# A change to a kernel

A Trainium2 kernel in Tile for eight cores. Each change is traced through the code before it is run; then its result is given, and at the end why.

## The inputs

From the reference program:

~~~python
D_MODEL = 1024
BATCH = 1
SEQ = 128
DEPTH = 1
DEC_BATCH = 1
DEC_SEQ = 1024
PAST_LEN = 128
GRID_W = 64
CHUNK = 128
D_G = 1024
G_HEADS = 8
G_DIM = D_G // G_HEADS
D_RNN = 1024
LRU_HEADS = 16
LRU_DIM = D_RNN // LRU_HEADS
CONV_W = 4
CONV_PAD_L = 2
LRU_C = 8.0
D_FF = 4 * D_MODEL
N_MOD = 6
EPS = 1e-6
SPLITS = [D_G, 2 * D_G, 2 * D_G + D_RNN, 2 * D_G + 2 * D_RNN, 2 * D_G + 2 * D_RNN + D_MODEL]
IN_COLS = 2 * D_G + 2 * D_RNN + 2 * D_MODEL
kernel_name = "hybrid_gmlp_rglru_diffusion_step"
_drawn_inputs = setup_float32
def setup_float32(seed: int = 0) -> dict:
    key = jax.random.key(0)
    ks = jax.random.split(key, 32)
    nrm = lambda k, s, sc: jax.random.normal(k, s, jnp.float32) * sc
    p_lam = jax.random.uniform(ks[20], (DEPTH, 2, D_RNN), jnp.float32, 0.9, 0.999)
    return {
        'x_prompt': nrm(ks[0], (BATCH, SEQ, D_MODEL), 1.0),
        'x_sample': nrm(ks[1], (DEC_BATCH, DEC_SEQ, D_MODEL), 1.0),
        'state_lru': nrm(ks[2], (DEC_BATCH, DEPTH, 2, D_RNN), 0.5),
        'c': nrm(ks[3], (DEC_BATCH, D_MODEL), 1.0),
        'c_ctx': nrm(ks[4], (D_MODEL,), 1.0),
        'w_ada': nrm(ks[5], (DEPTH, D_MODEL, N_MOD * D_MODEL), 0.5 * D_MODEL ** -0.5),
        'b_ada': nrm(ks[6], (DEPTH, N_MOD * D_MODEL), 0.01),
        'g_pre_mix': 1.0 + nrm(ks[7], (DEPTH, D_MODEL), 0.05),
        'g_post_mix': 1.0 + nrm(ks[8], (DEPTH, D_MODEL), 0.05),
        'g_pre_mlp': 1.0 + nrm(ks[9], (DEPTH, D_MODEL), 0.05),
        'g_post_mlp': 1.0 + nrm(ks[10], (DEPTH, D_MODEL), 0.05),
        'w_in': nrm(ks[11], (DEPTH, D_MODEL, IN_COLS), D_MODEL ** -0.5),
        'g_sgu': 1.0 + nrm(ks[12], (DEPTH, D_G), 0.05),
        'w_sp': nrm(ks[13], (DEPTH, G_HEADS, CHUNK, CHUNK), CHUNK ** -0.5),
        'b_sp': 1.0 + nrm(ks[14], (DEPTH, G_HEADS, CHUNK), 0.05),
        'conv_w': nrm(ks[15], (DEPTH, CONV_W, D_RNN), CONV_W ** -0.5),
        'conv_b': nrm(ks[16], (DEPTH, D_RNN), 0.01),
        'w_ra': nrm(ks[17], (DEPTH, 2, LRU_HEADS, LRU_DIM, LRU_DIM), LRU_DIM ** -0.5),
        'b_ra': nrm(ks[18], (DEPTH, 2, D_RNN), 0.1),
        'w_ri': nrm(ks[19], (DEPTH, 2, LRU_HEADS, LRU_DIM, LRU_DIM), LRU_DIM ** -0.5),
        'b_ri': nrm(ks[21], (DEPTH, 2, D_RNN), 0.1),
        'lam': jnp.log(p_lam) - jnp.log1p(-p_lam),
        'w_br_g': nrm(ks[22], (DEPTH, D_G, D_MODEL), D_G ** -0.5),
        'w_br_r': nrm(ks[23], (DEPTH, D_RNN, D_MODEL), D_RNN ** -0.5),
        'w_out': nrm(ks[24], (DEPTH, D_MODEL, D_MODEL), D_MODEL ** -0.5),
        'w_ff1': nrm(ks[25], (DEPTH, D_MODEL, D_FF), D_MODEL ** -0.5),
        'w_ff2': nrm(ks[26], (DEPTH, D_FF, D_MODEL), D_FF ** -0.5),
    }
def setup_float32(seed=0):
    import zlib
    import numpy as np
    out = dict(_drawn_inputs(seed))
    spreads = {}
    factors = {'state_lru': 7.429,
     'g_post_mix': 4.33,
     'g_pre_mlp': 3.628,
     'g_post_mlp': 4.108,
     'g_sgu': 7.947,
     'b_sp': 8.0,
     'b_ra': 2.868}
    for name, (base, spread) in spreads.items():
        noise = np.random.default_rng([zlib.crc32(name.encode()), seed]).standard_normal(out[name].shape)
        drawn = base * np.exp(spread * noise) if base else spread * noise
        out[name] = __import__('jax').numpy.asarray(drawn.astype(out[name].dtype))
    for name, factor in factors.items():
        out[name] = (out[name] * factor).astype(out[name].dtype)
    return out
def setup_inputs():
    return {k: jnp.asarray(v).astype(jnp.bfloat16) for k, v in setup_float32(0).items()}
~~~

## The kernel

This version passes the check below.

~~~python
from contextlib import ExitStack
from concourse import mybir, bass
from concourse.libnrt import PhysicalAddress, get_dma_mask_from_physical, logical_to_physical_core_id
from concourse.masks import make_identity
BF = mybir.dt.bfloat16
F32 = mybir.dt.float32
AF = mybir.ActivationFunctionType
OP = mybir.AluOpType
ET = mybir.EngineType
AX = ("core_a", "core_b", "hbm")
EPS = 1e-6
def input_shard_spec():
    return {
        "x_prompt": (None, AX, None),
        "x_sample": (None, AX, None),
        "c": (None, AX),
        "c_ctx": (AX,),
        "w_ada": (None, AX, None),
        "state_lru": (None, None, None, AX),
        "g_sgu": (None, AX),
        "w_sp": (None, AX, None, None),
        "b_sp": (None, AX, None),
        "conv_w": (None, None, AX),
        "conv_b": (None, AX),
        "w_ra": (None, None, AX, None, None),
        "b_ra": (None, None, AX),
        "w_ri": (None, None, AX, None, None),
        "b_ri": (None, None, AX),
        "lam": (None, None, AX),
        "w_ff1": (None, None, "hbm"),
        "w_ff2": (None, "hbm", None),
    }
def kernel(tc, ins, outs):
    nc = tc.nc
    P = 128
    NO = 144
    NH = (64, 80)
    HL = ((0, 64), (64, 144))
    FL = ((0, 96), (96, 144))
    SYNC = mybir.DependencyInfo(mybir.DependencyClass.Sync, mybir.DependencyReason.DATA)
    xp, xsamp = ins["x_prompt"][0], ins["x_sample"][0]
    out_p, out_s, out_st = outs[0][0], outs[1][0], outs[2][0, 0]
    with ExitStack() as es:
        cst = es.enter_context(tc.sbuf_pool(name="cst", bufs=1))
        big = es.enter_context(tc.sbuf_pool(name="big", bufs=1))
        ps = es.enter_context(tc.psum_pool(name="ps", bufs=1))
        def zbank(dt=F32, name="zb"):
            return ps.tile([P, 512 if dt == F32 else 1024], dt, name=name, tag="z", bufs=6)
        def sbank(shape, dt=F32, name="sbk"):
            return ps.tile(shape, dt, name=name, tag="s", bufs=2)
        xh = big.tile([P, 4, 8, 2 * NO], BF, name="xh", tag="xt")
        ss_all = cst.tile([P, 8, 9], F32, name="ss_all")
        ag_all = cst.tile([P, 8, 2, NO], BF, name="ag_all")
        yg_all = cst.tile([P, 8, NO], BF, name="yg_all")
        yr_all = cst.tile([P, 8, NO], BF, name="yr_all")
        h2p = [cst.tile([P, 8, n], BF, name=f"h2p{i}") for i, n in enumerate(NH)]
        fr = [cst.tile([P, 8, hi - lo], BF, name=f"fr{i}") for i, (lo, hi) in enumerate(FL)]
        st_all = cst.tile([2, 8, P], BF, name="st_all")
        tok_all = cst.tile([P, 8, 1], F32, name="tok_all")
        wbr2 = [big.tile([P, 8, 1024], BF, name=f"wb{i}") for i in range(2)]
        wbg, wbr = wbr2
        mod1_all = wbr[:, :, 0:64].bitcast(F32)
        mod2_all = wbr[:, :, 64:192].bitcast(F32)
        cc = es.enter_context(tc.collective(
            replica_groups=[list(range(8))], sems=19,
            shared_outs=[t[:] for t in (xh, ss_all, ag_all, yg_all, yr_all, *h2p, *fr, st_all, tok_all,
                                        *wbr2)]))
        sems = list(cc.sems)
        es.enter_context(tc.manual_schedule(engines={ET.PE, ET.Activation, ET.DVE, ET.Pool, ET.SP}))
        def allgather(dst, src, sem, pat="R p f -> S p R f"):
            inc = cc.remote_dma_broadcast_einops(dst[:], src[:], remote_sem=sem, repeat=pat)
            cc.wait_inc(sem, inc, acquire=[dst[:]])
        def alltoall(dst, src, sem, pat="R p S f -> S p R f"):
            inc = cc.remote_dma_broadcast_einops(dst[:], src[:], remote_sem=sem, rearrange=pat)
            cc.wait_inc(sem, inc, acquire=[dst[:]])
        def arms():
            for arm in tc.SwitchCoreId([ET.Pool], n=128):
                me = arm.logical % 8
                def target(r):
                    pd = logical_to_physical_core_id(arm.logical - me + r, arm.node_id_4 & 1, trn_type="TRN2")
                    pa = PhysicalAddress.from_phys(pd)
                    return dict(pid=pa.pnc, routing_id=pa.rid, dma_engine_mask=get_dma_mask_from_physical(arm.pa.phys, pd))
                yield me, target
        def to_partner(dst, src, sem):
            for me, target in arms():
                cc.remote_dma(dst[:], src, remote_sem=sem, **target(me ^ 1))
            cc.wait_inc(sem, 16, acquire=[dst[:]])
        chain = []
        def bigload(out, in_, depth=3, after=None):
            d = nc.sync.dma_start(out=out, in_=in_)
            if len(chain) >= depth:
                tc.add_manual_dep(d.ins, chain[-depth].ins.name, SYNC, reason="load depth")
            if after is not None:
                tc.add_manual_dep(d.ins, after.ins.name, SYNC, reason="leave the queues to the exchange")
            chain.append(d)
        U, V, XR, GR, GA, GB = range(6)
        rvb = cst.tile([56, P], BF, name="rvb")
        rv2 = cst.tile([13, P], BF, name="rv2")
        rv3 = cst.tile([24, P], BF, name="rv3", tag="rvb")
        cT = cst.tile([P, 2], BF, name="cT")
        wada = ins["w_ada"][0]
        ada1 = [big.tile([P, 1024], BF, name=f"ada1{m}", tag=f"w{6 + m}") for m in range(2)]
        xo_row = big.tile([P, 1024], BF, name="xo_row", tag="th2")
        xo_pr = big.tile([P, P], BF, name="xo_pr", tag="th3")
        with nc.allow_non_contiguous_dma("one value per partition"):
            nc.scalar.dma_start(out=cT[:, 0:1], in_=ins["c"].rearrange("o p -> p o"))
            nc.sync.dma_start(out=xo_row[:], in_=xsamp)
            nc.sync.dma_start(out=cT[:, 1:2], in_=ins["c_ctx"].rearrange("(p o) -> p o", o=1))
        nc.scalar.dma_start(out=xo_pr[:], in_=xp.rearrange("r (k p) -> (r k) p", p=P))
        nc.sync.dma_start(out=ada1[0][:], in_=wada[:, 0:1024])
        wsrc = ins["w_in"][0].rearrange("(k p) n -> p k n", p=P)
        win = [big.tile([P, 8, P], BF, name=f"win{m}", tag=f"w{m}") for m in range(6)]
        def load_w(m, after=None):
            bigload(win[m][:], wsrc[:, :, bass.ds(pid * 128 + m * 1024, 128)], after=after)
        nc.sync.dma_start(out=ada1[1][:], in_=wada[:, 1024:2048])
        pid = nc.sync.partition_id()
        load_w(XR)
        nc.sync.dma_start(out=rvb[0:48, :], in_=ins["b_ada"][0].rearrange("(k p) -> k p", p=P))
        nc.sync.dma_start(out=rvb[48:56, :], in_=ins["g_pre_mix"][0].rearrange("(k p) -> k p", p=P))
        nc.sync.dma_start(out=rv2[0:4, :], in_=ins["conv_w"][0])
        nc.sync.dma_start(out=rv2[4:5, :], in_=ins["conv_b"][:, :])
        nc.sync.dma_start(out=rv2[5:7, :], in_=ins["b_ra"][0])
        nc.sync.dma_start(out=rv2[7:9, :], in_=ins["b_ri"][0])
        ada2 = big.tile([P, 4096], BF, name="ada2", tag="ada2")
        def load_br(t, nm):
            src = ins[nm][0].rearrange("(k p) n -> p k n", p=P)
            for h in range(4):
                bigload(t[:, 2 * h:2 * h + 2], src[:, 2 * h:2 * h + 2])
        def late_loads(after):
            load_w(V, after)
            load_w(GA)
            load_w(U)
            for h in range(2):
                bigload(ada2[:, 2048 * h:2048 * h + 2048], wada[:, 2048 + 2048 * h:4096 + 2048 * h])
            load_w(GB)
            load_w(GR)
            for j, nm in enumerate(("g_post_mix", "g_pre_mlp", "g_post_mlp")):
                nc.sync.dma_start(out=rv3[8 * j:8 * j + 8, :], in_=ins[nm][0].rearrange("(k p) -> k p", p=P))
            load_br(wbg, "w_br_g")
        ident = cst.tile([P, P], BF, name="ident")
        make_identity(nc, ident[:])
        ones = cst.tile([P, P], BF, name="ones")
        nc.vector.memset(ones[:], 1.0)
        mhalf = cst.tile([P, 16], F32, name="mhalf")
        nc.vector.memset(mhalf[:], -0.5)
        epst = cst.tile([P, 1], F32, name="epst")
        nc.vector.memset(epst[:], EPS)
        quart = cst.tile([P, 1], F32, name="quart")
        nc.vector.memset(quart[:], 0.25)
        wblk = cst.tile([P, 4, P], BF, name="wblk")
        nc.vector.memset(wblk[:], 0.0)
        rowt = cst.tile([P, 256], BF, name="rowt")
        nc.vector.memset(rowt[:], 0.0)
        xrb = big.tile([P, 1158], BF, name="xrb", tag="xrb")
        nc.vector.memset(xrb[:, 0:2], 0.0)
        nc.vector.memset(xrb[:, 1026:1029], 0.0)
        nc.vector.memset(xrb[:, 1157:1158], 0.0)
        blk = big.tile([P, P], F32, name="blk", tag="L3")
        nc.gpsimd.memset(blk[:], 1.0)
        for sg, base in ((1, 0), (-1, 7)):
            nc.gpsimd.affine_select(out=blk[:], in_=blk[:], compare_op=OP.is_ge, fill=0.0, base=base,
                                    pattern=[[-8 * sg, 16], [0, 8]], channel_multiplier=sg)
        for gi, nm in enumerate(("w_ra", "w_ri")):
            for h in range(2):
                nc.gpsimd.dma_start(out=wblk[64 * h:64 * h + 64, 2 * gi:2 * gi + 2, 64 * h:64 * h + 64],
                                    in_=ins[nm][0, :, h].rearrange("d i j -> i d j"))
        nc.gpsimd.dma_start(out=rv2[9:11, :], in_=ins["state_lru"][0, 0])
        nc.gpsimd.dma_start(out=rv2[11:13, :], in_=ins["lam"][0])
        warm = cst.tile([P, 1], F32, name="warm")
        thc = cst.tile([P, 2], F32, name="thc")
        nc.scalar.activation(warm[:], epst[:], AF.Tanh)
        nc.scalar.activation(thc[:], cT[:], AF.Tanh, scale=0.5)
        nc.scalar.activation(warm[:], epst[:], AF.Sqrt)
        tch = cst.tile([P, 2], F32, name="tch")
        scT = cst.tile([P, 2], BF, name="scT")
        ssx = cst.tile([P, 2], F32, name="ssx")
        sxp = cst.tile([P, 1], F32, name="sxp")
        junk = big.tile([P, 1024], BF, name="junk", tag="L5")
        xhr = big.tile([P, 1024], BF, name="xhr", tag="L0")
        xhp = big.tile([P, P], BF, name="xhp", tag="L1")
        nc.vector.scalar_tensor_tensor(junk[:], xo_row[:], 1.0, xo_row[:], OP.mult, OP.mult, accum_out=ssx[:, 0:1])
        nc.vector.scalar_tensor_tensor(junk[:, 0:128], xo_pr[:], 1.0, xo_pr[:], OP.mult, OP.mult, accum_out=sxp[:])
        nc.vector.scalar_tensor_tensor(tch[:], thc[:], 1.0, cT[:], OP.add, OP.mult)
        nc.vector.tensor_scalar(scT[:], tch[:], 0.5, None, OP.mult)
        sps_ = sbank([P, 1], name="sps_")
        nc.tensor.matmul(sps_[:], lhsT=blk[:], rhs=sxp[:], start=True, stop=True)
        rsx = cst.tile([P, 2], F32, name="rsx")
        nc.scalar.activation(rsx[:, 0:1], ssx[:, 0:1], AF.Sqrt, scale=1.0 / 1024, bias=epst[:])
        nc.scalar.activation(rsx[:, 1:2], sps_[:], AF.Sqrt, scale=1.0 / 1024, bias=epst[:])
        nc.vector.reciprocal(rsx[:, 0:1], rsx[:, 0:1])
        nc.vector.tensor_scalar(xhr[:, 0:256], xo_row[:, 0:256], rsx[:, 0:1], None, OP.mult)
        nc.scalar.activation(xhr[:, 512:1024], xo_row[:, 512:1024], AF.Copy, scale=rsx[:, 0:1])
        nc.vector.reciprocal(rsx[:, 1:2], rsx[:, 1:2])
        nc.vector.tensor_scalar(xhp[:], xo_pr[:], rsx[:, 1:2], None, OP.mult)
        v1 = cst.tile([P, 56], F32, name="v1")
        cs = cst.tile([P, 2], F32, name="cs")
        ncs = cst.tile([P, 2], F32, name="ncs")
        def modpart(w, n, dst):
            for t in range(n):
                nc.tensor.matmul(dst[:, 2 * t:2 * t + 2], lhsT=w(t), rhs=scT[:], start=True, stop=True, skip_group_check=True)
        pm1 = sbank([P, 32], name="pm1")
        modpart(lambda t: ada1[t // 8][:, 128 * (t % 8):128 * (t % 8) + 128], 16, pm1)
        m1p = cst.tile([P, 32], F32, name="m1p", tag="mp")
        nc.vector.tensor_copy(m1p[:], pm1[:])
        allgather(mod1_all, m1p, sems[0])
        nc.vector.tensor_scalar(xhr[:, 256:512], xo_row[:, 256:512], rsx[:, 0:1], None, OP.mult)
        wps = sbank([P, P], name="wps")
        def keep_warm(n):
            for _ in range(n):
                nc.tensor.matmul(wps[:], lhsT=ident[:], rhs=ones[:], start=True, stop=True)
        xhs = big.tile([P, 4, 2 * NO], BF, name="xhs", tag="L2")
        xhs_v = xhs[:].rearrange("p j (k t) -> p (j k) t", t=NO)
        xo = big.tile([P, 8, NO], BF, name="xo")
        def rows_T(rows, pr, dst, after):
            tpp = sbank([P, P], BF, "tpp")
            nc.tensor.transpose(tpp[:], pr[:], ident[:])
            nc.vector.tensor_copy(dst[:, :, 128:144], tpp[:].rearrange("p (r k) -> p k r", k=8))
            for b in range(2):
                tp = zbank(BF)
                for kk in range(4):
                    nc.tensor.transpose(tp[:, 128 * kk:128 * kk + 128], rows[:, 512 * b + 128 * kk:512 * b + 128 * kk + 128], ident[:])
                for h in range(2):
                    j = 2 * b + h
                    d = (nc.scalar.copy if b else nc.vector.tensor_copy)(
                        dst[:, 2 * j:2 * j + 2, 0:128], tp[:, 256 * h:256 * h + 256].rearrange("p (k t) -> p k t", t=128))
                    after(j, d)
        def send_piece(j, d):
            allgather(xh[:, j], xhs[:, j], sems[(1, 15, 17, 18)[j]])
            if j == 3:
                late_loads(d)
        rows_T(xhr, xhp, xhs_v, send_piece)
        wsp = cst.tile([P, P], BF, name="wsp", tag="wsp")
        nc.gpsimd.dma_start(out=wsp[:], in_=ins["w_sp"][0, 0])
        nc.gpsimd.dma_start(out=rowt[0:1, 0:128], in_=ins["b_sp"][0])
        nc.gpsimd.dma_start(out=rowt[0:1, 128:256], in_=ins["g_sgu"][:, :])
        tpb = sbank([P, 56], BF, "tpb")
        nc.tensor.transpose(tpb[:], rvb[:], ident[0:56, 0:56])
        nc.vector.tensor_copy(v1[:], tpb[:])
        rows_T(xo_row, xo_pr, xo, lambda j, d: None)
        tpv2 = sbank([P, 13], BF, "tpv2")
        keep_warm(12)
        nc.tensor.transpose(tpv2[:], rv2[:], ident[0:13, 0:13])
        v2 = cst.tile([P, 35], F32, name="v2")
        lamt = cst.tile([P, 2], F32, name="lamt")
        convw, convb = v2[:, 24:28], v2[:, 28:29]
        hS = big.tile([P, 8, 1152], BF, name="hS", tag="hS")
        A1 = cst.tile([P, 8, 2], F32, name="A1")
        m1 = cst.tile([P, 16, 2], F32, name="m1", tag="ms")
        def modsum(dst, src, o):
            nc.vector.tensor_reduce(dst.rearrange("p n c -> p (n c)"), src.rearrange("p r n -> p n r"), mybir.AxisListType.X, OP.add)
            nc.vector.tensor_tensor(dst, dst, v1[:, o:o + dst.shape[1]].unsqueeze(2).broadcast_to(list(dst.shape)), OP.add)
        modsum(m1[:], mod1_all, 0)
        nc.vector.scalar_tensor_tensor(A1[:], m1[:, 8:16], 1.0, v1[:, 48:56].unsqueeze(2).broadcast_to([P, 8, 2]), OP.add, OP.mult)
        def modulate(j):
            src = [xh[:, j, :, NO * kk:NO * kk + NO] for kk in range(2)]
            for kk in range(2):
                k = 2 * j + kk
                nc.vector.tensor_scalar(hS[:, k, 0:1024].rearrange("p (r t) -> p r t", t=128), src[kk][:, :, 0:128],
                                        A1[:, k, 0:1], m1[:, k, 0:1], OP.mult, OP.add)
            for kk in range(2):
                k = 2 * j + kk
                dst = hS[:, k, 1024:1152].rearrange("p (r t) -> p r t", t=16)
                if j == 3:
                    nc.scalar.activation(dst, src[kk][:, :, 128:144], AF.Identity, scale=A1[:, k, 1:2], bias=m1[:, k, 1:2])
                else:
                    nc.vector.tensor_scalar(dst, src[kk][:, :, 128:144], A1[:, k, 1:2], m1[:, k, 1:2], OP.mult, OP.add)
        PIECES = ((0, 512), (512, 1024), (1024, 1152))
        def zpiece(m, lo, hi):
            zp = zbank()
            for k in range(8):
                nc.tensor.matmul(zp[:, 0:hi - lo], lhsT=win[m][:, k, :], rhs=hS[:, k, lo:hi], start=(k == 0), stop=(k == 7))
            return zp
        W = 1155
        xr_ps = {}
        def xr_mm(j):
            for i, (lo, hi) in enumerate(PIECES):
                if j == 0:
                    xr_ps[i] = zbank()
                for k in (2 * j, 2 * j + 1):
                    nc.tensor.matmul(xr_ps[i][:, 0:hi - lo], lhsT=win[XR][:, k, :], rhs=hS[:, k, lo:hi], start=(k == 0), stop=(k == 7))
        def xr_ev(j):
            lo, hi = PIECES[j]
            off = 2 + lo if lo < 1024 else 1029
            (nc.vector.tensor_copy if j == 1 else nc.scalar.copy)(xrb[:, off:off + hi - lo], xr_ps[j][:, 0:hi - lo])
        gv = big.tile([P, 9, P], BF, name="gv", tag="gv")
        gsq = big.tile([P, 9, P], BF, name="gsq", tag="gsq")
        ssv = cst.tile([P, 9], F32, name="ssv")
        v_ps = {}
        def v_mm(c):
            c0 = c // 4 * 4
            if c == c0:
                v_ps[c0] = zbank()
            for k in range(8):
                nc.tensor.matmul(v_ps[c0][:, 128 * (c - c0):128 * (c - c0) + 128], lhsT=hS[:, k, 128 * c:128 * c + 128],
                                 rhs=win[V][:, k, :], start=(k == 0), stop=(k == 7))
        def v_ev(c0, c1):
            nc.scalar.activation(gv[:, c0:c1], v_ps[c0][:, 0:128 * (c1 - c0)].rearrange("p (c f) -> p c f", f=P), AF.Gelu_apprx_tanh)
        dg = cst.tile([P, 4, P], BF, name="dg")
        hb = cst.tile([P, 4], F32, name="hb")
        sp = cst.tile([P, 8], F32, name="sp")
        def small_consts():
            nc.vector.tensor_copy(v2[:, 24:35], tpv2[:, 0:11])
            nc.vector.tensor_copy(lamt[:], tpv2[:, 11:13])
            lam = lamt[:]
            nc.vector.tensor_scalar(sp[:, 0:2], lam, -1.0, None, OP.mult)
            nc.vector.tensor_tensor(sp[:, 2:4], lam, sp[:, 0:2], OP.min)
            nc.scalar.activation(sp[:, 4:6], sp[:, 2:4], AF.Exp)
            nc.scalar.activation(sp[:, 6:8], sp[:, 4:6], AF.Ln, bias=1.0)
            nc.scalar.activation(warm[:], epst[:], AF.Gelu_apprx_tanh)
            for k in range(4):
                nc.vector.tensor_scalar(dg[:, k], ident[:], convw[:, k:k + 1], None, OP.mult)
            nc.vector.tensor_scalar(hb[:], v2[:, 29:33], 0.5, None, OP.mult)
        def decay_consts():
            nc.vector.scalar_tensor_tensor(cs[:], sp[:, 0:2], 0.0, sp[:, 6:8], OP.max, OP.add)
            nc.vector.tensor_scalar(ncs[:], cs[:], -4.0, None, OP.mult)
            nc.vector.tensor_scalar(cs[:], cs[:], -8.0, None, OP.mult)
        for j in range(4):
            modulate(j)
            xr_mm(j)
            if j == 0:
                small_consts()
            if j == 3:
                decay_consts()
                for i in range(3):
                    xr_ev(i)
        xc = big.tile([P, W], BF, name="xc", tag="xc")
        GP = ((0, 512), (512, 1024), (1024, W))
        def conv(j):
            lo, hi = GP[j]
            zp = zbank()
            for k in range(4):
                nc.tensor.matmul(zp[:, 0:hi - lo], lhsT=dg[:, k], rhs=xrb[:, lo + k:hi + k], start=(k == 0), stop=(k == 3))
            if j == 1:
                nc.scalar.activation(xc[:, lo:hi], zp[:, 0:hi - lo], AF.Identity, bias=convb)
            else:
                nc.vector.tensor_scalar(xc[:, lo:hi], zp[:, 0:hi - lo], convb, None, OP.add)
        th = [big.tile([P, W], F32, name=f"th{g}", tag=f"L{2 + g}") for g in range(2)]
        th += [big.tile([P, W], BF, name=f"th{g}", tag=f"th{g}") for g in (2, 3)]
        def gate(g, j):
            lo, hi = GP[j]
            gp = zbank()
            nc.tensor.matmul(gp[:, 0:hi - lo], lhsT=wblk[:, g, :], rhs=xc[:, lo:hi], start=True, stop=True)
            nc.scalar.activation(th[g][:, lo:hi], gp[:, 0:hi - lo], AF.Tanh, bias=hb[:, g:g + 1], scale=0.5)
        v_mm(8)
        for j in range(3):
            conv(j)
        v_mm(0)
        v_mm(1)
        gate(0, 0)
        gate(1, 0)
        v_mm(2)
        gate(2, 0)
        gate(3, 0)
        v_mm(3)
        gate(0, 1)
        gate(1, 1)
        v_ev(8, 9)
        v_mm(4)
        v_mm(5)
        gate(2, 1)
        gate(3, 1)
        v_ev(0, 4)
        v_mm(6)
        v_mm(7)
        for g in range(4):
            gate(g, 2)
        v_ev(4, 8)
        tpw = sbank([P, P], BF, "tpw")
        nc.tensor.transpose(tpw[:], wsp[:], ident[:])
        wspT = cst.tile([P, P], BF, name="wspT")
        nc.vector.tensor_copy(wspT[:], tpw[:])
        gps = sbank([P, P], name="gps")
        nc.tensor.matmul(gps[:], lhsT=ones[:], rhs=rowt[:, 128:256], start=True, stop=True)
        gbc = cst.tile([P, P], BF, name="gbc", tag="wsp")
        nc.vector.tensor_copy(gbc[:], gps[:])
        pm2 = sbank([P, 64], name="pm2")
        modpart(lambda t: ada2[:, 128 * t:128 * t + 128], 32, pm2)
        m2p = cst.tile([P, 64], F32, name="m2p", tag="mp")
        nc.vector.tensor_tensor(gsq[:], gv[:], gv[:], OP.mult)
        nc.vector.tensor_reduce(ssv[:], gsq[:], mybir.AxisListType.X, OP.add)
        allgather(ss_all, ssv, sems[2])
        vn = big.tile([P, 9, P], BF, name="vn", tag="vn")
        nc.gpsimd.tensor_tensor(vn[:], gv[:], gbc[:].unsqueeze(1).broadcast_to([P, 9, P]), OP.mult)
        nc.vector.tensor_copy(m2p[:], pm2[:])
        allgather(mod2_all, m2p, sems[3])
        for d in range(2):
            nc.vector.scalar_tensor_tensor(th[2 + d][:], th[2 + d][:], 1.0, xc[:], OP.add, OP.mult)
        av = [big.tile([P, W], F32, name=f"av{d}", tag=f"L{d}") for d in range(2)]
        ty = [big.tile([P, W], F32, name=f"ty{d}", tag=f"L{4 + d}") for d in range(2)]
        ag = big.tile([P, 8, 2, NO], BF, name="ag", tag="ag")
        yg = big.tile([P, 8, NO], BF, name="yg", tag="yg")
        yr = big.tile([P, 8, NO], BF, name="yr", tag="yr")
        gu = big.tile([P, 1152], BF, name="gu", tag="gu")
        def slots(t, lo, hi):
            return t[:, lo // 128:hi // 128, 0:128] if lo < 1024 else t[:, :, 128:144]
        def pview(ap, lo):
            return ap.rearrange("p (s t) -> p s t", t=128 if lo < 1024 else 16)
        for d in range(2):
            nc.scalar.activation(ty[d][:], th[d][:], AF.Exp, bias=cs[:, d:d + 1], scale=cs[:, d:d + 1])
        for d in range(2):
            nc.scalar.activation(av[d][:], th[d][:], AF.Exp, bias=ncs[:, d:d + 1], scale=ncs[:, d:d + 1])
        for idx in range(3):
            lo, hi = PIECES[idx]
            zp = zpiece(GA, lo, hi)
            nc.scalar.activation(slots(ag[:, :, 0], lo, hi), pview(zp[:, 0:hi - lo], lo), AF.Tanh, scale=0.5)
        def raw_u(idx):
            lo, hi = PIECES[idx]
            zp = zpiece(U, lo, hi)
            nc.vector.tensor_copy(gu[:, lo:hi], zp[:, 0:hi - lo])
        rv = cst.tile([P, 9], F32, name="rv")
        nc.vector.tensor_reduce(rv[:], ss_all[:].rearrange("p r c -> p c r"), mybir.AxisListType.X, OP.add)
        nc.vector.tensor_scalar(rv[:], rv[:], 1.0 / 1024, EPS, OP.mult, OP.add)
        nc.gpsimd.tensor_tensor(rv[:], rv[:], mhalf[:, 0:9], OP.pow)
        tpv3 = sbank([P, 24], BF, "tpv3")
        nc.tensor.transpose(tpv3[:], rv3[:], ident[0:24, 0:24])
        nc.vector.tensor_scalar(v2[:, 0:8], tpv3[:, 0:8], 0.5, None, OP.mult)
        nc.vector.tensor_copy(v2[:, 8:24], tpv3[:, 8:24])
        nc.vector.tensor_scalar(v1[:, 32:40], v1[:, 32:40], 1.0, None, OP.add)
        raw_u(0)
        raw_u(1)
        raw_u(2)
        for c in range(9):
            nc.vector.tensor_scalar(vn[:, c], vn[:, c], rv[:, c:c + 1], None, OP.mult)
        M4 = big.tile([P, 4, 64], F32, name="M4", tag="ggr")
        M2 = cst.tile([P, 32, 2], F32, name="M2", tag="ms")
        nc.gpsimd.tensor_tensor(M4[:], mod2_all[:, 0:4], mod2_all[:, 4:8], OP.add)
        nc.gpsimd.tensor_tensor(M4[:, 0:2], M4[:, 0:2], M4[:, 2:4], OP.add)
        nc.gpsimd.tensor_tensor(M4[:, 0], M4[:, 0], M4[:, 1], OP.add)
        nc.gpsimd.tensor_tensor(M2[:], M4[:, 0].rearrange("p (n c) -> p n c", c=2), v1[:, 16:48].unsqueeze(2).broadcast_to([P, 32, 2]), OP.add)
        worder = (6, 7, XR, V, GA, GB, U, GR)
        wout = [big.tile([P, 1024], BF, name=f"wout{k}", tag=f"w{k}") for k in worder[:4]]
        srco = ins["w_out"][0].rearrange("(k p) n -> p k n", p=P)
        for k in range(4):
            bigload(wout[k][:], srco[:, k])
        load_br(wbr, "w_br_r")
        coef = cst.tile([P, 3, 8, 2], F32, name="coef")
        def vecb(o):
            return v2[:, o:o + 8].unsqueeze(2).broadcast_to([P, 8, 2])
        for q, o, g in ((0, 0, 0), (1, 16, 8), (2, 24, 16)):
            nc.gpsimd.tensor_tensor(coef[:, q], M2[:, o:o + 8], vecb(g), OP.mult)
        sq = big.tile([P, 2, W], BF, name="sq", tag="xt")
        ggr = big.tile([P, 1152], BF, name="ggr", tag="ggr")
        for d in range(2):
            nc.scalar.activation(sq[:, d], ty[d][:], AF.Sqrt, scale=-0.25, bias=quart[:])
        def spatial(idx):
            lo, hi = PIECES[idx]
            c0, c1 = lo // 128, hi // 128
            n = c1 - c0
            zp = zbank()
            nc.tensor.matmul(zp[:, 0:128 * n], lhsT=ones[:], rhs=rowt[:, 0:128].unsqueeze(1).broadcast_to([P, n, P]), start=True, stop=False,
                             skip_group_check=True)
            for c in range(c0, c1):
                nc.tensor.matmul(zp[:, 128 * (c - c0):128 * (c - c0) + 128], lhsT=vn[:, c], rhs=wspT[:], start=False, stop=(c == c1 - 1),
                                 skip_group_check=True)
            return zp
        hv = [big.tile([P, W], BF, name=f"hv{d}", tag=f"L{2 + d}") for d in range(2)]
        def scan(d):
            a, b, h, h0 = av[d], ty[d], hv[d], v2[:, 33 + d:34 + d]
            if d == 0:
                nc.vector.tensor_tensor_scan(h[:, 0:1024], a[:, 0:1024], b[:, 0:1024], h0, OP.mult, OP.add)
                nc.vector.tensor_tensor_scan(h[:, 1027:W], a[:, 1027:W], b[:, 1027:W], 0.0, OP.mult, OP.add)
            else:
                nc.vector.tensor_tensor_scan(h[:, 1023::-1], a[:, 1023::-1], b[:, 1023::-1], h0, OP.mult, OP.add)
                nc.vector.tensor_tensor_scan(h[:, W - 1:1026:-1], a[:, W - 1:1026:-1], b[:, W - 1:1026:-1], 0.0, OP.mult, OP.add)
        def drive(d):
            nc.vector.scalar_tensor_tensor(ty[d][:], sq[:, d], 0.5e-6, th[2 + d][:], OP.max, OP.mult)
        drive(0)
        scan(0)
        nc.scalar.activation(gu[:], gu[:], AF.Gelu_apprx_tanh)
        for idx in range(3):
            lo, hi = PIECES[idx]
            zp = zpiece(GB, lo, hi)
            nc.scalar.activation(slots(ag[:, :, 1], lo, hi), pview(zp[:, 0:hi - lo], lo), AF.Tanh, scale=0.5)
        sps = [spatial(idx) for idx in range(3)]
        for idx in range(3):
            lo, hi = PIECES[idx]
            nc.vector.tensor_tensor(slots(yg, lo, hi), pview(gu[:, lo:hi], lo), pview(sps[idx][:, 0:hi - lo], lo), OP.mult)
        drive(1)
        alltoall(yg_all, yg, sems[5])
        alltoall(ag_all, ag, sems[4], "R p S j f -> S p R j f")
        for idx in range(3):
            lo, hi = PIECES[idx]
            zp = zpiece(GR, lo, hi)
            nc.scalar.activation(ggr[:, lo:hi], zp[:, 0:hi - lo], AF.Gelu_apprx_tanh)
        nc.scalar.activation(warm[:], epst[:], AF.Sqrt)
        scan(1)
        st2 = cst.tile([P, 2], BF, name="st2")
        nc.vector.tensor_tensor(hv[0][:, 0:1024], hv[0][:, 0:1024], hv[1][:, 0:1024], OP.add)
        nc.vector.tensor_copy(st2[:, 0:1], hv[0][:, W - 1:W])
        nc.vector.tensor_copy(st2[:, 1:2], hv[1][:, 1027:1028])
        nc.vector.tensor_tensor(hv[0][:, 1027:W], hv[0][:, 1027:W], hv[1][:, 1027:W], OP.add)
        for lo, hi in ((0, 1024), (1024, 1152)):
            o = lo if lo == 0 else 1027
            yr_op = nc.vector.tensor_tensor(slots(yr, lo, hi), pview(hv[0][:, o:o + hi - lo], lo), pview(ggr[:, lo:hi], lo), OP.mult)
        alltoall(yr_all, yr, sems[6])
        wout += [big.tile([P, 1024], BF, name=f"wout{k}", tag=f"w{k}") for k in worder[4:]]
        ff1 = big.tile([P, 8, 2048], BF, name="ff1")
        ff2 = [big.tile([P, 8, 1024], BF, name=f"ff2{h}", tag=("xt", "hS")[h]) for h in range(2)]
        src1 = ins["w_ff1"][0].rearrange("(k p) n -> p k n", p=P)
        src2 = ins["w_ff2"][0].rearrange("(k p) n -> p k n", p=P)
        for k in range(4, 7):
            bigload(wout[k][:], srco[:, k])
        bigload(wout[7][:], srco[:, 7], after=yr_op)
        for k in range(8):
            bigload(ff1[:, k], src1[:, k])
        for h in range(8):
            bigload(ff2[h // 4][:, 2 * (h % 4):2 * (h % 4) + 2], src2[:, 2 * h:2 * h + 2])
        cx = [big.tile([P, 8, NO], dt, name=f"cx{q}", tag=tg) for q, (dt, tg) in
              enumerate(((BF, "L4"), (BF, "L5"), (BF, "ag"), (BF, "xc")))]
        csrc = (coef[:, 0], M2[:, 8:16], coef[:, 1], coef[:, 2])
        for q in (0, 2, 1, 3):
            nc.gpsimd.tensor_copy(cx[q][:, :, 0:128], csrc[q][:, :, 0:1].broadcast_to([P, 8, 128]))
            nc.gpsimd.tensor_copy(cx[q][:, :, 128:144], csrc[q][:, :, 1:2].broadcast_to([P, 8, 16]))
        def full(dt, name, tag):
            return big.tile([P, 8, NO], dt, name=name, tag=tag)
        TB1, TB2 = full(BF, "tb1", "L0"), full(BF, "tb2", "L1")
        X1, TT = full(BF, "x1", "L2"), full(BF, "t", "L3")
        MGT, SQ = full(BF, "mg", "gu"), full(BF, "sq", "gv")
        H2 = [big.tile([P, 8, n], BF, name=f"h2{i}", tag=("vn", "gsq")[i]) for i, n in enumerate(NH)]
        def stage(lhs, rhs, nk, n, m0, m1):
            zp = zbank()
            for m in range(m0, m1):
                for k in range(nk):
                    nc.tensor.matmul(zp[:, (m - m0) * n:(m - m0 + 1) * n], lhsT=lhs(k, m), rhs=rhs(k), start=(k == 0), stop=(k == nk - 1))
            return zp[:, 0:(m1 - m0) * n].rearrange("p (m t) -> p m t", t=n)
        def cols(w):
            return lambda k, m: w[:, k, 128 * m:128 * m + 128]
        MG = (((0, 8),), ((0, 4), (4, 8)))
        def branch(t, w, src, j, i, g):
            (lo, hi), (m0, m1) = HL[i], MG[i][g]
            zv = stage(cols(w), lambda k: src[:, k, lo:hi], 8, hi - lo, m0, m1)
            nc.vector.scalar_tensor_tensor(t[:, m0:m1, lo:hi], ag_all[:, m0:m1, j, lo:hi], 1.0, zv, OP.add, OP.mult)
        def branch_r(i, g):
            (lo, hi), (m0, m1) = HL[i], MG[i][g]
            branch(TB2, wbr, yr_all, 1, i, g)
            nc.vector.tensor_tensor(MGT[:, m0:m1, lo:hi], TB1[:, m0:m1, lo:hi], TB2[:, m0:m1, lo:hi], OP.add)
        def ssum(lo, hi):
            sps = sbank([P, hi - lo], name="ssps")
            for m in range(8):
                nc.tensor.matmul(sps[:], lhsT=ones[:], rhs=SQ[:, m, lo:hi], start=(m == 0), stop=(m == 7))
            return sps
        def rstd(sps, tag):
            n = sps.shape[1]
            sd = cst.tile([P, n], F32, name=f"sd{tag}", tag="sd")
            r = cst.tile([P, n], BF, name=f"rst{tag}", tag="rst", bufs=2)
            nc.scalar.activation(sd[:], sps[:], AF.Sqrt, scale=1.0 / 1024, bias=epst[:])
            with nc.allow_low_precision("row scale, as the activations it scales"):
                nc.vector.reciprocal(r[:], sd[:])
            return r[:].unsqueeze(1).broadcast_to([P, 8, n])
        zo = {}
        def outproj(i, g):
            (lo, hi), (m0, m1) = HL[i], MG[i][g]
            zo[i, g] = stage(lambda k, m: wout[k][:, 128 * m:128 * m + 128], lambda k: MGT[:, worder_k(k), lo:hi], 8, hi - lo, m0, m1)
            nc.scalar.activation(SQ[:, m0:m1, lo:hi], zo[i, g], AF.Square, scale=0.5)
        def out_ev(i, g):
            (lo, hi), (m0, m1) = HL[i], MG[i][g]
            nc.vector.tensor_tensor(TT[:, m0:m1, lo:hi], zo[i, g], cx[0][:, m0:m1, lo:hi], OP.mult)
        def worder_k(k):
            return k
        def mid1(i, sps):
            lo, hi = HL[i]
            r = rstd(sps, f"a{i}")
            nc.vector.tensor_tensor(TT[:, :, lo:hi], TT[:, :, lo:hi], r, OP.mult)
            nc.vector.tensor_tensor(X1[:, :, lo:hi], TT[:, :, lo:hi], xo[:, :, lo:hi], OP.add)
            nc.scalar.activation(SQ[:, :, lo:hi], X1[:, :, lo:hi], AF.Square)
            nc.vector.tensor_tensor(TT[:, :, lo:hi], X1[:, :, lo:hi], cx[2][:, :, lo:hi], OP.mult)
        def mid2(i, sps):
            lo, hi = HL[i]
            r = rstd(sps, f"b{i}")
            nc.vector.tensor_tensor(TT[:, :, lo:hi], TT[:, :, lo:hi], r, OP.mult)
            nc.vector.tensor_tensor(H2[i][:], TT[:, :, lo:hi], cx[1][:, :, lo:hi], OP.add)
            to_partner(h2p[i], H2[i][:], sems[7 + i])
        ft2 = big.tile([P, 2, 16, NO], BF, name="ft2", tag="ada2")
        fto, ftp = ft2[:, 0], ft2[:, 1]
        nrl = [0]
        def ff1_group(ft, src, i, m0, m1):
            lo, hi = HL[i]
            n = hi - lo
            zv = stage(cols(ff1), lambda k: src[:, k], 8, n, m0, m1)
            nrl[0] += 1
            rl = big.tile([P, m1 - m0, n], BF, name=f"rl{n}", tag=("rl", "xrb")[nrl[0] % 2])
            nc.scalar.activation(rl[:], zv, AF.Relu)
            nc.vector.tensor_tensor(ft[:, m0:m1, lo:hi], rl[:], rl[:], OP.mult)
        for i in range(2):
            for g in range(len(MG[i])):
                branch(TB1, wbg, yg_all, 0, i, g)
        branch_r(0, 0)
        branch_r(1, 0)
        outproj(0, 0)
        out_ev(0, 0)
        branch_r(1, 1)
        sA1 = ssum(*HL[0])
        mid1(0, sA1)
        outproj(1, 0)
        outproj(1, 1)
        sA2 = ssum(*HL[0])
        out_ev(1, 0)
        mid2(0, sA2)
        out_ev(1, 1)
        tok = cst.tile([P, 1], F32, name="tok")
        nc.gpsimd.tensor_copy(tok[:], MGT[:, 7, 143:144])
        allgather(tok_all, tok, sems[12])
        sB1 = ssum(*HL[1])
        mid1(1, sB1)
        for m0 in (0, 8):
            ff1_group(fto, H2[0], 0, m0, m0 + 8)
        sB2 = ssum(*HL[1])
        mid2(1, sB2)
        for m0 in (0, 8):
            ff1_group(ftp, h2p[0], 0, m0, m0 + 8)
        for m0 in range(0, 16, 4):
            ff1_group(fto, H2[1], 1, m0, m0 + 4)
        x1row = big.tile([P, 2, 1024], BF, name="x1row", tag="L1")
        tp = zbank(BF)
        for k in range(8):
            nc.tensor.transpose(tp[0:96, 128 * k:128 * k + 128], X1[:, k, 0:96], ident[:])
        nc.scalar.copy(x1row[0:96, 0], tp[0:96, :])
        tp = zbank(BF)
        for k in range(8):
            o = 64 * (k // 4)
            nc.tensor.transpose(tp[o:o + 64, 128 * (k % 4):128 * (k % 4) + 128], X1[:, k, 80:144], ident[:])
        nc.scalar.copy(x1row[:, 1, 0:512], tp[:, 0:512])
        tps = sbank([2, P], BF, name="tps")
        nc.tensor.transpose(tps[:], st2[:], ident[:])
        strow = cst.tile([2, P], BF, name="strow")
        nc.vector.tensor_copy(strow[:], tps[:])
        allgather(st_all, strow, sems[11])
        for m0 in range(0, 16, 4):
            ff1_group(ftp, h2p[1], 1, m0, m0 + 4)
        nc.sync.dma_start(out=out_st.rearrange("s (r p) -> s r p", p=P), in_=st_all[:])
        yrow = [big.tile([96, 1024], BF, name="yrow0", tag="th2"), big.tile([128, 512], BF, name="yrow1", tag="th3")]
        for t in yrow:
            nc.gpsimd.tensor_copy(t[:, 0:8], tok_all[0:t.shape[0], :, 0])
        GB2 = full(BF, "gf", "gu")
        fs = [big.tile([P, 8, hi - lo], BF, name=f"fs{i}", tag=("yg", "vn")[i]) for i, (lo, hi) in enumerate(FL)]
        def ff2_mm(ft, j, m0, m1):
            lo, hi = FL[j]
            n = hi - lo
            zp = zbank()
            for m in range(m0, m1):
                for k in range(16):
                    nc.tensor.matmul(zp[:, (m - m0) * n:(m - m0 + 1) * n], lhsT=ff2[k // 8][:, k % 8, 128 * m:128 * m + 128], rhs=ft[:, k, lo:hi],
                                     start=(m == m0 and k == 0), stop=(k == 15), skip_group_check=True)
            return zp[:, 0:(m1 - m0) * n].rearrange("p (m t) -> p m t", t=n)
        def partner_mm(j, m0, m1, sem):
            nc.scalar.copy(fs[j][:, m0:m1], ff2_mm(ftp, j, m0, m1))
            if sem is not None:
                s0 = 0
                to_partner(fr[j][:, s0:m1], fs[j][:, s0:m1], sem)
        own_z = {}
        def own_mm(j, m0, m1):
            own_z[j, m0] = ff2_mm(fto, j, m0, m1)
        def own_ev(j, m0, m1):
            lo, hi = FL[j]
            zv = own_z[j, m0]
            nc.tensor.matmul(zv, lhsT=ident[:], rhs=fr[j][:, m0:m1], start=False, stop=True, skip_group_check=True)
            nc.scalar.activation(SQ[:, m0:m1, lo:hi], zv, AF.Square)
            nc.vector.tensor_tensor(GB2[:, m0:m1, lo:hi], zv, cx[3][:, m0:m1, lo:hi], OP.mult)
        def own_pe(j, ps2, m0, m1):
            lo, hi = (FL[0], (80, 144))[j]
            n = hi - lo
            sps, tp = ps2
            for o in ((0,), (0, 64))[j]:
                for m in range(m0, m1):
                    nc.tensor.matmul(sps[o:o + n, :], lhsT=SQ[:, m, lo:hi], rhs=ones[:, 0:1], start=(m == 0), stop=(m == 7),
                                     skip_group_check=True)
            for k in range(m0, m1):
                o, c = (0, k) if j == 0 else (64 * (k // 4), k % 4)
                nc.tensor.transpose(tp[o:o + n, 128 * c:128 * c + 128], GB2[:, k, lo:hi], ident[:])
        def send_rows(dst, src, sem):
            for me, target in arms():
                if me:
                    cc.remote_dma(dst[:, me], src, remote_sem=sem, **target(0))
                else:
                    inc = sum(target(r)["dma_engine_mask"].bit_count() for r in range(1, 8))
                    cc.wait_inc(sem, inc, acquire=[dst])
        def own_rows(j, ps2):
            sps, tp = ps2
            np_ = (96, 128)[j]
            r = cst.tile([P, 1], F32, name=f"rr{j}")
            nc.scalar.activation(r[0:np_, :], sps[0:np_, :], AF.Sqrt, scale=1.0 / 1024, bias=epst[0:np_, :])
            nc.vector.reciprocal(r[0:np_, :], r[0:np_, :])
            for h in range((2, 1)[j]):
                c = slice(512 * h, 512 * h + 512)
                nc.vector.scalar_tensor_tensor(yrow[j][:, c], tp[0:np_, c], r[0:np_, :], x1row[0:np_, j, c], OP.mult, OP.add)
                if j == 0:
                    send_rows(wbr2[0][0:96, :, c], yrow[0][:, c], sems[(13, 16)[h]])
                else:
                    send_rows(wbr2[1][:, :, c], yrow[1][:], sems[14])
        OS = out_s.rearrange("(r t) d -> t r d", t=128)
        OPR = out_p.rearrange("(r t) d -> t r d", t=16)
        t0 = sbank([P, 1], name="ssr"), None
        partner_mm(0, 0, 4, None)
        partner_mm(0, 4, 8, sems[9])
        own_mm(0, 0, 4)
        own_mm(0, 4, 8)
        own_ev(0, 0, 4)
        own_ev(0, 4, 8)
        partner_mm(1, 0, 4, None)
        partner_mm(1, 4, 8, sems[10])
        t0 = t0[0], zbank(BF)
        own_pe(0, t0, 0, 8)
        own_rows(0, t0)
        t1 = sbank([P, 1], name="ssr1"), zbank(BF)
        own_mm(1, 0, 4)
        own_ev(1, 0, 4)
        own_mm(1, 4, 8)
        own_ev(1, 4, 8)
        own_pe(1, t1, 0, 4)
        own_pe(1, t1, 4, 8)
        own_rows(1, t1)
        with tc.If(pid == 0):
            nc.sync.dma_start(out=OS[0:96, 0], in_=yrow[0][:])
            for h in range(2):
                c = slice(512 * h, 512 * h + 512)
                nc.sync.dma_start(out=OS[0:96, 1:8, c], in_=wbr2[0][0:96, 1:8, c])
            for own in (True, False):
                for h in range(2):
                    c, o = slice(512 * h, 512 * h + 512), 64 * h
                    r = 0 if own else slice(1, 8)
                    src = yrow[1] if own else wbr2[1][:, 1:8, 0:512]
                    nc.sync.dma_start(out=OS[96:128, r, c], in_=src[o + 16:o + 48])
                    nc.sync.dma_start(out=OPR[:, r, c], in_=src[o + 48:o + 64])
~~~

## The check

Each version is built for the chip and then run in the instruction-level simulator with its race detector on. The run must end, and the outputs must be finite and agree with the reference within bounds. A version can fail by a data race, a semaphore race, a deadlock, NaN or inf, wrong values, a read of memory that it has not written, or a refusal by the build. The simulator fills memory that was never written with NaN and refuses most reads of bytes that still belong to an earlier tile. Tile gives a tile its slot at its first write; tiles of one tag take their slots in the order in which the code first writes them, while other ready work may be reordered; a deadlock over slots is found when the kernel is built. The race detector takes semaphore waits and drains, with what follows from them, as order. Queue order serves between TensorE's matmuls and transposes, except in the row-tile case below; on another engine it does not order a compute instruction's write after an earlier compute instruction's read, whatever the distance. It also counts as data races, when nothing orders them, two engines on one PSUM bank and 32-partition quadrant, reads included; two matmuls from different row tiles of one tiling mode into one bank and quadrant; and two Pool instructions in which different Q7 cores both read or both write the same 16 partitions, the cores being counted from each operand's start partition. A wait on an engine's compute instruction covers its earlier compute instructions. Most reads of SBUF or PSUM bytes last written under another tensor's name are refused, padding included.

## Change 1, to the kernel above

~~~diff
--- before.py
+++ after.py
@@ -314,11 +314,19 @@
             nc.vector.scalar_tensor_tensor(cs[:], sp[:, 0:2], 0.0, sp[:, 6:8], OP.max, OP.add)
             nc.vector.tensor_scalar(ncs[:], cs[:], -4.0, None, OP.mult)
             nc.vector.tensor_scalar(cs[:], cs[:], -8.0, None, OP.mult)
+        xsq = big.tile([P, 8, NH[0]], BF, name="xsq", tag="L4")
+        nc.scalar.activation(xsq[:], xo[:, :, 0:NH[0]], AF.Square)
+        s1_ps = sbank([P, NH[0]], name="s1_ps")
+        s1 = big.tile([P, NH[0]], F32, name="s1", tag="th3")
         for j in range(4):
             modulate(j)
             xr_mm(j)
             if j == 0:
                 small_consts()
+            if j == 1:
+                for k in range(8):
+                    nc.tensor.matmul(s1_ps[:], lhsT=ones[:], rhs=xsq[:, k], start=(k == 0), stop=(k == 7))
+                nc.vector.tensor_copy(s1[:], s1_ps[:])
             if j == 3:
                 decay_consts()
                 for i in range(3):
@@ -525,15 +533,19 @@
             return zp[:, 0:(m1 - m0) * n].rearrange("p (m t) -> p m t", t=n)
         def cols(w):
             return lambda k, m: w[:, k, 128 * m:128 * m + 128]
-        MG = (((0, 8),), ((0, 4), (4, 8)))
-        def branch(t, w, src, j, i, g):
-            (lo, hi), (m0, m1) = HL[i], MG[i][g]
-            zv = stage(cols(w), lambda k: src[:, k, lo:hi], 8, hi - lo, m0, m1)
+        MG = (((0, 4), (4, 8)), ((0, 4), (4, 8)))
+        def branch_mm(w, src, i, m0, m1):
+            lo, hi = HL[i]
+            return stage(cols(w), lambda k: src[:, k, lo:hi], 8, hi - lo, m0, m1)
+        def branch_ev(t, j, i, m0, m1, zv):
+            lo, hi = HL[i]
             nc.vector.scalar_tensor_tensor(t[:, m0:m1, lo:hi], ag_all[:, m0:m1, j, lo:hi], 1.0, zv, OP.add, OP.mult)
-        def branch_r(i, g):
-            (lo, hi), (m0, m1) = HL[i], MG[i][g]
-            branch(TB2, wbr, yr_all, 1, i, g)
-            nc.vector.tensor_tensor(MGT[:, m0:m1, lo:hi], TB1[:, m0:m1, lo:hi], TB2[:, m0:m1, lo:hi], OP.add)
+            if j:
+                nc.vector.tensor_tensor(MGT[:, m0:m1, lo:hi], TB1[:, m0:m1, lo:hi], TB2[:, m0:m1, lo:hi], OP.add)
+        def branch_g(i, m0, m1):
+            branch_ev(TB1, 0, i, m0, m1, branch_mm(wbg, yg_all, i, m0, m1))
+        def branch_r(i, m0, m1):
+            branch_ev(TB2, 1, i, m0, m1, branch_mm(wbr, yr_all, i, m0, m1))
         def ssum(lo, hi):
             sps = sbank([P, hi - lo], name="ssps")
             for m in range(8):
@@ -581,21 +593,47 @@
             rl = big.tile([P, m1 - m0, n], BF, name=f"rl{n}", tag=("rl", "xrb")[nrl[0] % 2])
             nc.scalar.activation(rl[:], zv, AF.Relu)
             nc.vector.tensor_tensor(ft[:, m0:m1, lo:hi], rl[:], rl[:], OP.mult)
-        for i in range(2):
-            for g in range(len(MG[i])):
-                branch(TB1, wbg, yg_all, 0, i, g)
-        branch_r(0, 0)
-        branch_r(1, 0)
-        outproj(0, 0)
-        out_ev(0, 0)
-        branch_r(1, 1)
-        sA1 = ssum(*HL[0])
-        mid1(0, sA1)
+        branch_g(0, 0, 8)
+        branch_g(1, 0, 4)
+        branch_g(1, 4, 8)
+        branch_r(0, 0, 8)
+        branch_r(1, 0, 4)
+        for g in range(2):
+            outproj(0, g)
+            out_ev(0, g)
+        n0 = NH[0]
+        zr1 = zbank()
+        for m in range(4, 8):
+            for k in range(8):
+                nc.tensor.matmul(zr1[:, (m - 4) * NH[1]:(m - 3) * NH[1]], lhsT=wbr[:, k, 128 * m:128 * m + 128], rhs=yr_all[:, k, n0:NO],
+                                 start=(k == 0), stop=(k == 7))
+            if m == 5:
+                sA1 = ssum(*HL[0])
+        XT, T2 = TB1[:, :, 0:n0], TB2[:, :, 0:n0]
+        nc.vector.tensor_tensor(XT, TT[:, :, 0:n0], xo[:, :, 0:n0], OP.mult)
+        nc.scalar.activation(T2, TT[:, :, 0:n0], AF.Square)
+        rA = rstd(sA1, "a0")
+        rA1 = rA[:, 0]
+        branch_ev(TB2, 1, 1, 4, 8, zr1[:, 0:4 * NH[1]].rearrange("p (m t) -> p m t", t=NH[1]))
+        s23 = sbank([P, 2, n0], name="s23")
+        for q, src in enumerate((XT, T2)):
+            for m in range(8):
+                nc.tensor.matmul(s23[:, q], lhsT=ones[:], rhs=src[:, m], start=(m == 0), stop=(m == 7))
+        qA = cst.tile([P, n0], F32, name="qA")
+        nc.vector.tensor_tensor(qA[:], s23[:, 1], rA1, OP.mult)
+        nc.vector.tensor_tensor(TT[:, :, 0:n0], TT[:, :, 0:n0], rA, OP.mult)
+        nc.vector.scalar_tensor_tensor(qA[:], s23[:, 0], 2.0, qA[:], OP.mult, OP.add)
+        nc.vector.tensor_tensor(X1[:, :, 0:n0], TT[:, :, 0:n0], xo[:, :, 0:n0], OP.add)
+        nc.vector.tensor_tensor(qA[:], qA[:], rA1, OP.mult)
+        nc.vector.tensor_tensor(qA[:], qA[:], s1[:], OP.add)
+        rB = rstd(qA, "b0")
+        nc.vector.tensor_tensor(TT[:, :, 0:n0], X1[:, :, 0:n0], cx[2][:, :, 0:n0], OP.mult)
         outproj(1, 0)
         outproj(1, 1)
-        sA2 = ssum(*HL[0])
+        nc.vector.tensor_tensor(TT[:, :, 0:n0], TT[:, :, 0:n0], rB, OP.mult)
+        nc.vector.tensor_tensor(H2[0][:], TT[:, :, 0:n0], cx[1][:, :, 0:n0], OP.add)
+        to_partner(h2p[0], H2[0][:], sems[7])
         out_ev(1, 0)
-        mid2(0, sA2)
         out_ev(1, 1)
         tok = cst.tile([P, 1], F32, name="tok")
         nc.gpsimd.tensor_copy(tok[:], MGT[:, 7, 143:144])
~~~

### Trace

1. The diff, hunk by hunk.
 - Hunk 1a: before the modulate loop, `xsq` (`big`, tag `L4`, [P,8,64] BF, 1024 B) is written by a Square of `xo[:, :, 0:64]`. `s1_ps` (PSUM tag `s`, bufs=2) and `s1` (`big`, tag `th3`, [P,64] F32, 256 B) are declared.
 - Hunk 1b: at `j == 1`, eight matmuls write `s1_ps` and a DVE copy writes `s1`.
 - Hunk 2: `MG[0]` becomes two groups; `branch` is split into `branch_mm`, `branch_ev` and `branch_g`.
 - Hunk 3: the first half's `mid1(0)`/`mid2(0)` are replaced by an algebraic form with `zr1` (tag `z`), `s23` (tag `s`), `qA` (`cst`, 256 B), `XT`/`T2` as views of `TB1`/`TB2`, and two `rstd` calls. `to_partner(h2p[0], H2[0][:], sems[7])` is now inline.

2. `xsq` on `L4`. Which tiles share the tag? `ty[0]` has tag `f"L{4 + d}"`, so `L4`; `cx[0]` has `L4`. `junk` is `L5`. First writes come in the order `xsq` (before the loop), `ty[0]` (its Exp), `cx[0]`. The last read of `xsq` is the eighth matmul at `j == 1`, which reads only `xsq` and `ones`. The source `xo` is filled by `rows_T(xo_row, xo_pr, xo, ...)`, including columns 0..63. `ty[0]` therefore gets its slot after an early matmul. This closes at `lhsT=ones[:], rhs=xsq[:, k]`.

3. `s1_ps` on tag `s` with two slots. The first writes just before it are `wps` (in `keep_warm(12)`) and `tpv2`. The two slots then hold `wps`, whose last access is in `keep_warm`, and `tpv2`, last read in `small_consts` at `j == 0`. `s1_ps` takes the slot of `wps`. Its own last read is the copy to `s1`. The next, `tpw`, and `gps` follow without trouble. Is there a zero-region overlap with the open `xr_ps` groups? Those lie in `z` banks and `s1_ps` has its own bank, so `start=(k == 0)` clears nothing of theirs. Closed.

4. `s1` on `th3`. Which tiles share this tag in `big`, opened with `bufs=1`?
 - `xo_pr = big.tile([P, P], BF, name="xo_pr", tag="th3")`
 - the new `s1`
 - `th += [big.tile([P, W], BF, name=f"th{g}", tag=f"th{g}") for g in (2, 3)]`, so `th[3]`
 - `yrow[1]` with `tag="th3"`.
 One slot serves all four, in order of first write.

5. Order of first writes. `xo_pr` is written by the opening DMA; its last reader is the `tpp` transpose in the second `rows_T`, so `s1` can take the slot at `nc.vector.tensor_copy(s1[:], s1_ps[:])`. The next first write under `th3` is `gate(3, 0)`: `nc.scalar.activation(th[3][:, 0:512], ...)`. That needs `s1` released, and the release depends on every accessor of `s1`.

6. Where is `s1` last read? The only read is in hunk 3: `nc.vector.tensor_tensor(qA[:], qA[:], s1[:], OP.add)`, after `rA`, `s23` and the out-projection of the first half. So `gate(3, 0)` on Activation waits for that DVE add.

7. Does that add depend on `gate(3, 0)`? By data:
 - `qA` is built from `s23`, which sums `XT` and `T2`, views made from `TT[:, :, 0:n0]`.
 - `TT` comes from `out_ev(0, g)`, which reads `zo[0, g]`, computed from `MGT`.
 - `MGT` comes from `TB2`, which comes from `yr_all`.
 - `yr_all` arrives by `alltoall(yr_all, yr, sems[6])`.
 - `yr` is the product of `hv[0]`, after `hv[1]` is added, and `ggr`.
 - `hv[1]` is from `scan(1)`, reading `ty[1]` written by `drive(1)`, which reads `th[3]`.
 Hence `th[3]` needs `s1` released, `s1` needs the add, and the add needs `th[3]`. This is a closed cycle.

8. Could reordering escape it? The kernel opens `tc.manual_schedule(engines={ET.PE, ET.Activation, ET.DVE, ET.Pool, ET.SP})`. Even with free order, once `s1` holds the slot the cycle is one of slot and data, so no order serves. Could `th[3]` take its slot before `s1`? Tiles of one tag are first written in code order, and the copy to `s1` at `j == 1` stands before `gate(3, 0)`. A second slot does not exist, since `big` has `bufs=1` and neither tile passes its own `bufs`. Might `s1` sit beside `th[3]` in the 2310-byte slot? A slot holds one live tile of its tag, so the 256 bytes do not coexist. The cycle stands.

9. Hunk 2. `branch_g(0, 0, 8)` uses 8 × 64 = 512 fp32 columns, one bank. `branch_g(1, 0, 4)` uses 4 × 80 = 320. `outproj(0, g)` uses 4 × 64 = 256 for m0 = 0 and 4. `outproj(1, g)` is unchanged. Each `MGT` block for rows 64..143 is covered by `branch_r(1, 0, 4)` and the `zr1` evacuation for 4..8. Closed.

10. Hunk 3, operands. `nc.vector.tensor_tensor(qA[:], s23[:, 1], rA1, OP.mult)` has one PSUM input and one SBUF input; the Trainium skill's PSUM page allows at most one PSUM tensor input to VectorE, and this keeps to it. `s23[:, 0]` with `qA` is likewise one. `s23` is 2 × 64 fp32, 512 B in one bank; its two groups run one after the other, so the second `start` clears bits only after the first has finished. `rA[:, 0]` of the broadcast gives [P,64]. `rstd(qA, "b0")` takes n from `qA.shape[1]` = 64.

11. Hunk 3, algebra and overwrites. With z' = TT, r = rA and x = xo, the sum of (z'r + x)² is r²·Σz'² + 2r·Σz'x + Σx². The code forms (2·s23[0] + s23[1]·r)·r + s1, which matches. `XT` overwrites `TB1[:, :, 0:64]` after `branch_r(0, 0, 8)` read it; the late `branch_ev` reads columns 64..143 only. `T2` does the same with `TB2`. `sA1` is opened amid `zr1` but in another bank. The tag `rst` has two slots and `rA` is last read before `rst` for `a1` is written. Closed.

12. Waits removed with `mid1(0)`/`mid2(0)`: only the one inside `to_partner` on `sems[7]`, re-added once. `sems[8]` still comes from `mid2(1)`. SBUF growth is 256 B for `qA`, which is small.

13. Weighing. One fault was found, and it is certain on every schedule: the `th3` slot cycle of steps 4 to 8. It is met while slots are allocated, at build, before any value or race could be seen. Nothing else in the diff failed. The forecast is a deadlock over slots: `gate(3, 0)` waits for the release of `s1`, which waits for work that needs `th[3]`.

Verdict before the run: it deadlocks (chance of passing: 3 in 100).

### Result

The version deadlocked.

~~~text
concourse.bass_interp.DeadlockException: Deadlock detected!
Tile wout1_690 (needed by I-694, InstDMACopy from kernel.py::90) is waiting for a slot of tag 'w1' of pool 'big' (bufs=1); all of that tag's slots are held by win1_135.
Tile th3_405 (needed by I-469, InstActivation from kernel.py::351) is waiting for a slot of tag 'th3' (without tag= or offset=, a tile's tag is its name) of pool 'big' (bufs=1); all of that tag's slots are held by s1_330.
Tile zb_502 (needed by I-503, InstMatmult from kernel.py::350) is waiting for a slot of tag 'z' of pool 'ps' (bufs=6); all of that tag's slots are held by zb_406, zb_433, zb_467, zb_478, zb_481, zb_485.
If the tiles on a line above must be live at the same time, raise bufs= for their tag or give some of them another tag.
Core 0, ins I-480, InstActivation from kernel.py::351 deadlocked waiting for instruction I-469, InstActivation from kernel.py::351 to start in instruction I-480
Core 0, ins I-483, InstActivation from kernel.py::351 deadlocked waiting for instruction I-480, InstActivation from kernel.py::351 to start in instruction I-483
Core 0, ins I-484, InstActivation from kernel.py::297 deadlocked waiting for instruction I-483, InstActivation from kernel.py::351 to start in instruction I-484
Core 0, ins I-504, InstActivation from kernel.py::351 deadlocked waiting for instruction I-503, InstMatmult from kernel.py::350 to complete in instruction I-504
Core 0, ins I-504, InstActivation from kernel.py::351 deadlocked waiting for instruction I-484, InstActivation from kernel.py::297 to start in instruction I-504
Core 0, ins I-506, InstMatmult from kernel.py::350 deadlocked waiting for instruction I-503, InstMatmult from kernel.py::350 to start in instruction I-506
Core 0, ins I-507, InstActivation from kernel.py::351 deadlocked waiting for instruction I-506, InstMatmult from kernel.py::350 to complete in instruction I-507
[cut]
~~~

## Trying a fix

Steps 4 to 8 already found this fault. In the message th3_405, needed by I-469, waits for tag `th3` of pool `big` (bufs=1), held by s1_330. The lines for `w1` and `z` likely follow from that stall. The repair must give `s1` a slot that no tile needs before its last read.

~~~diff
--- before.py
+++ after.py
@@ -318,5 +318,5 @@
         nc.scalar.activation(xsq[:], xo[:, :, 0:NH[0]], AF.Square)
         s1_ps = sbank([P, NH[0]], name="s1_ps")
-        s1 = big.tile([P, NH[0]], F32, name="s1", tag="th3")
+        s1 = big.tile([P, NH[0]], F32, name="s1", tag="rl")
         for j in range(4):
             modulate(j)
~~~

Tag `rl` is next first written by the second `ff1_group`, which reads `H2[0]` and so follows the last read of `s1`; no cycle remains. `s1` needs 256 B of a slot that is already 1024 B, so the patch adds no space. Separate space would be tight: a count puts both pools near 212640 B of about 212,800. The remaining risks are that count, with `qA` in it, and an unseen fault in hunk 3. They weigh little. Chance of passing: 88 in 100.

The patched version passed the check.

The pass confirms that the new tag for `s1` ends the slot deadlock, in the check; the patched version was not run on a chip. The patch cures the fault: `s1` keeps its early write and late read, and no part of the change is given up. The space total remains a hand count, and no run tested hunk 3 alone.

## Why change 1 failed

Rule, from the message and Tile's slot behaviour: a tag of a pool with one buffer, whose tiles pass no `bufs` of their own, holds one live tile, and its tiles are first written in code order. A tile whose release needs the result of a later tile of its tag closes a cycle.

In the first kernel the slot passed from `xo_pr`, last read by an early transpose, straight to `th[3]`, with no long-lived tile between them. That protected these lines.

On a chip. The build stops while the instructions are being ordered, so no program exists and nothing reaches a chip.

The trace in hindsight. The forecast was right. Steps 4 to 8 decided it and hold: the shared tag, the order of first writes, the single late reader and the data path back to `th[3]`. The message agrees with step 8: it gives `bufs=1` for the pool and `s1_330` as the holder of the one slot. The patched version changes only the tag of `s1`, and its pass agrees with the closures in steps 2, 3 and 9 to 12, though it tests none of them alone. The trace did not foresee the stalls on `z` and `w1` that the message also lists.

To carry over. When a new tile that is written early and read late borrows the tag of a single-slot pool, list every tile of that tag in order of first write, and check that no read of the new tile depends, through data or through work queued ahead of it, on any later tile in that list.
